# A change to a kernel

A Trainium2 kernel in raw Bass. Each change is traced through the code before it is run; then its result is given, and at the end why.

## The inputs

From the reference program:

~~~python
D_MODEL = 1024
BATCH = 1
SEQ = 256
DEPTH = 1
EPS = 1e-6
NEG_INF = -1e30
FORCE_BONUS = 1e4
NSA_HEADS = 8
NSA_KV_GROUPS = 2
NSA_HPG = NSA_HEADS // NSA_KV_GROUPS
NSA_HEAD_DIM = 64
CMP_BLOCK = 32
CMP_STRIDE = 16
CMP_HIDDEN = 128
SEL_BLOCK = 64
SEL_TOPK = 16
N_LOCAL_FORCED = 2
WINDOW = 512
SEL_Q_CHUNK = 64
Q_BLOCK = 128
MLA_HEADS = 8
MLA_Q_LORA = 256
MLA_KV_LORA = 128
MLA_NOPE_DIM = 64
MLA_ROPE_DIM = 32
MLA_V_DIM = 64
ROPE_THETA = 10000.0
PEER_HEADS = 8
PEER_N_KEYS = 128
PEER_N_EXPERTS = PEER_N_KEYS * PEER_N_KEYS
PEER_QUERY_DIM = 256
PEER_TOPK = 16
PEER_TOKEN_CHUNK = 256
NSA_Q_W = NSA_HEADS * NSA_HEAD_DIM
NSA_KV_W = NSA_KV_GROUPS * NSA_HEAD_DIM
NSA_GATE_W = 3 * NSA_HEADS
MLA_OUT_W = MLA_HEADS * MLA_V_DIM
IN_SPLITS = (NSA_Q_W, NSA_KV_W, NSA_KV_W, NSA_KV_W, NSA_KV_W, NSA_KV_W, NSA_KV_W, NSA_GATE_W,
             MLA_Q_LORA, MLA_KV_LORA, MLA_ROPE_DIM, D_MODEL, D_MODEL)
IN_WIDTH = sum(IN_SPLITS)
~~~

The reference program's inputs, by name, type and shape:

~~~text
x: float32 [1, 256, 1024]
positions: int32 [1, 256]
norm1_g: float32 [1, 1024]
w_in: float32 [1, 1024, 3768]
nsa_cmp_pos_k: float32 [1, 32, 64]
nsa_cmp_w1_k: float32 [1, 2048, 128]
nsa_cmp_w2_k: float32 [1, 128, 64]
nsa_cmp_pos_v: float32 [1, 32, 64]
nsa_cmp_w1_v: float32 [1, 2048, 128]
nsa_cmp_w2_v: float32 [1, 128, 64]
mla_q_norm_g: float32 [1, 256]
mla_kv_norm_g: float32 [1, 128]
mla_w_uq: float32 [1, 256, 768]
mla_w_ukv: float32 [1, 128, 1024]
w_branch_nsa: float32 [1, 512, 1024]
w_branch_mla: float32 [1, 512, 1024]
w_out: float32 [1, 1024, 1024]
norm2_g: float32 [1, 1024]
peer_w_query: float32 [1, 1024, 2048]
peer_sub_keys_1: float32 [1, 128, 128]
peer_sub_keys_2: float32 [1, 128, 128]
peer_expert_down: float32 [1, 16384, 1024]
peer_expert_up: float32 [1, 16384, 1024]
norm_f_g: float32 [1024]
~~~

## The kernel

This version passes the check below. Parts that the changes do not touch are left out, as marked.

~~~python
from contextlib import ExitStack
import numpy as np
import concourse.bass as bass
from concourse import mybir
F32 = mybir.dt.float32
U32 = mybir.dt.uint32
I32 = mybir.dt.int32
ALU = mybir.AluOpType
ACT = mybir.ActivationFunctionType
AXX = mybir.AxisListType.X
P = 128
DM = 1024
TOK = 256
NT = TOK // P
KC = DM // P
HD = 64
# ... lines 17 to 24 left out
LOWEST = -3e38
# ... lines 26 to 39 left out
MLA_W = 416
# ... lines 41 to 44 left out
        self.eng, self.sem, self.n, self.turn = eng, sem, 0, 0
# ... lines 46 to 54 left out
def bc(ap, dims):
    return bass.AP(ap.tensor, ap.offset, [list(ap.ap[0])] + [list(d) for d in dims])
# ... lines 57 to 65 left out
def block_program(nc, a, out):
    ctx = ExitStack()
    with ctx:
        def sb(name, words, dt=F32):
            return ctx.enter_context(nc.sbuf_tensor(name, [P, words], dt))
        def sem(name):
            return ctx.enter_context(nc.semaphore(name))
        region_q = sb("region_q", 16384)
        region_w = sb("region_w", 16384)
        x_sb = sb("x_sb", 2048)
        gates = sb("gates", 4096)
        xT = sb("xT", 2048)
        oT = sb("oT", 2048)
        dn_spare = sb("dn_spare", 1024)
        pool_bd = sb("pool_bd", 6400)
        ident = sb("ident", 128)
        skT = sb("skT", 256)
        g1c = sb("g1c", 8)
        g2c = sb("g2c", 8)
        gmc = sb("gmc", 3)
        stat = sb("stat", 64)
        io16 = sb("io16", 16)
        o_mla1 = sb("o_mla1", 512)
        banks = [ctx.enter_context(nc.psum_tensor(f"bank{i}", [P, 512], F32)) for i in range(4)]
        xn_ps = ctx.enter_context(nc.psum_tensor("xn_ps", [P, DM], F32))
        banks += [xn_ps[:, 0:512], xn_ps[:, 512:DM]]
        banks += [ctx.enter_context(nc.psum_tensor(f"bank{i}", [P, 512], F32)) for i in (6, 7)]
        def view(t, at, *dims):
            n = int(np.prod(dims))
            v = t[:, at:at + n]
            if len(dims) == 2:
                return v.rearrange("p (a b) -> p a b", a=dims[0])
            if len(dims) == 3:
                return v.rearrange("p (a b c) -> p a b c", a=dims[0], b=dims[1])
            return v
        xs = view(x_sb, 0, 2, 1024)
        gt = view(gates, 0, 2, 2048)
        xTv = view(xT, 0, 8, 256)
        gfb = view(xT, 0, 1024)
        oTv = view(oT, 0, 8, 256)
        win = [view(region_q, 4096 * b, 4096) for b in range(2)]
        xsum1, xsum2 = view(dn_spare, 0, 4, P), view(dn_spare, 512, 4, P)
        wsum1, wsum2 = view(x_sb, 0, 4, 256), view(x_sb, 1024, 4, 256)
        def chunk(c):
            return win[c % 2][:, 0:8 * CHUNKS[c][1]].rearrange("p (k n) -> p k n", k=KC)
        at = [8192]
        def in_q(*dims):
            v = view(region_q, at[0], *dims)
# ... lines 114 to 117 left out
        S_sb = [in_q(2, 256) for _ in range(2)]
        P_sb = [in_q(2, 256) for _ in range(2)]
        PT_sb = [in_q(512) for _ in range(2)]
        o_nsa = [in_q(512) for _ in range(2)]
        o_tmp = in_q(512)
        sk_in = o_tmp[:, 0:256]
        Sc = o_tmp[:, 256:512]
        assert at[0] <= 16384
        wq = view(region_q, 0, KC, 2048)
        wbn = view(region_w, 0, 4, 1024)
        wbm = view(region_w, 4096, 4, 1024)
        wo = view(region_w, 8192, KC, 1024)
        at[0] = 4096
        def in_w(*dims):
            v = view(region_w, at[0], *dims)
            at[0] += int(np.prod(dims))
            return v
        w_uqn = in_w(2, NH, HD)
        mlaT = in_w(3, 256)
        rope = in_w(2, 12, 32)
        w_uk = in_w(NH, HD)
        w_uq, w_ukv = view(region_w, 0, 2, NH * QKW), view(region_w, 2 * NH * QKW, NH, 2 * HD)
        w1 = [in_w(16, P) for _ in range(2)]
        kvc = [in_w(256) for _ in range(2)]
        kk = [[in_w(256) for _ in range(2)] for _ in range(2)]
        blk = [in_w(16, 32) for _ in range(2)]
        assert at[0] <= 14336
        km = view(region_w, 14336, 8, 256).rearrange("p (j e) n -> p j e n", e=2)
        at[0] = 2 * NH * QKW + NH * 2 * HD
        mla_tok = in_w(2, MLA_W)
        ropt = [in_w(12, 16) for _ in range(2)]
        trig = in_w(2, 2, 16)
        ang = in_w(5, 32)
# ... lines 151 to 157 stand in the diff
        at[0] = 0
        def in_b(*dims):
            v = view(pool_bd, at[0], *dims)
            at[0] += int(np.prod(dims))
            return v
        qT = in_b(4, 256)
        keyT = [in_b(256) for _ in range(2)]
        val = [in_b(2, P) for _ in range(2)]
# ... lines 166 to 169 left out
        nsag = sb("nsag", 48)
        kcT = sb("kcT", 32)
        biasC = sb("biasC", 256)
        maskC = sb("maskC", 32)
        blkmask = sb("blkmask", 8)
        PTc = sb("PTc", 256)
        coef = sb("coef", 64)
        sums = sb("sums", 56)
        mxs = sb("mxs", 8)
# ... lines 179 to 191 left out
        soft, cof = (in_b(STEPS * TOP) for _ in range(2))
# ... lines 193 to 197 left out
        top_i = sb("top_i", 32, U32)
        pos_i = sb("pos_i", 16, U32)
        ab_i = sb("ab_i", 32, U32)
        chosen = sb("chosen", STEPS * TOP, U32)
        pos_i32 = sb("pos_i32", 2, I32)
        x_in = [sem(f"x_in{t}") for t in range(2)]
        win_in = [sem(f"win_in{b}") for b in range(2)]
        win_q_in = sem("win_q_in")
        win0_in = [sem(f"win0_in{k}") for k in range(KC)]
        win1_in = [sem(f"win1_in{h}") for h in range(2)]
        g1_in = sem("g1_in")
        vec_in, mla_w_in, mla_w_packed, cmp_w_in, g2_in, sk_sem, pos_in = (sem(n) for n in (
            "vec_in", "mla_w_in", "mla_w_packed", "cmp_w_in", "g2_in", "sk_sem", "pos_in"))
        wbn_in, wbm_in, wo_in, wq_in, gf_in = (sem(n) for n in ("wbn_in", "wbm_in", "wo_in", "wq_in", "gf_in"))
        wq01_in = sem("wq01_in")
        kk_in, wo_late_in = sem("kk_in"), sem("wo_late_in")
        clear = sem("clear")
        id_ready, mask_ready, const_ready = sem("id_ready"), sem("mask_ready"), sem("const_ready")
# ... lines 216 to 222 stand in the diff
        mt_mm, mt_cp = sem("mt_mm"), sem("mt_cp")
        g_mm, g_act, g_dve, gate_ready = sem("g_mm"), sem("g_act"), sem("g_dve"), sem("gate_ready")
        xsum_ready, wsum_ready = sem("xsum_ready"), sem("wsum_ready")
        x_back = [sem(f"x_back{t}") for t in range(2)]
        j_mm = sem("j_mm")
# ... lines 228 to 232 left out
        hid_mm, hid_u, hid_t, hid_ready = sem("hid_mm"), sem("hid_u"), sem("hid_t"), sem("hid_ready")
# ... lines 234 to 254 left out
        own_dve, own_act, own_pool = sem("own_dve"), sem("own_act"), sem("own_pool")
        UNITS = [(kind, t, j) for kind in ("sel", "win", "mla") for t in range(2) for j in range(4)]
        def heads(kind, j):
            return (2 * j, 2 * j + 1) if kind == "mla" else (j, 4 + j)
        HALVES = (slice(0, HD), slice(HD, P))
# ... lines 260 to 265 left out
        def x_part(t, kh):
            return xTv[:, 4 * kh:4 * kh + 4, t * P:(t + 1) * P]
        def w_part(c, kh, nh):
            return chunk(4 + c)[:, 4 * kh:4 * kh + 4, 256 * nh:256 * nh + 256]
        def gate_part(c, t, nh):
            return gt[:, t, 512 * c + 256 * nh:512 * c + 256 * nh + 256]
# ... lines 272 to 275 left out
        def xt_bank(t, half):
            return ((2, 3), (0, 1))[t][half]
# ... lines 278 to 290 left out
            return table[:, bass.ds(s * TOP + k, 1)]
        def expert_bank(s, half):
            return 2 * tile_of(s) + half
        w_in = a["w_in"]
        tok_rows = [slice(t * P, (t + 1) * P) for t in range(2)]
# ... lines 296 to 301 stand in the diff
        RSTD, GELU_C2, GELU_S1, HALF = 18, 36, 38, 40
        def per_token(what, t):
            return stat[:, what + t:what + t + 1]
        cols = [slice(half * 512, (half + 1) * 512) for half in range(2)]
        def up_row(n, at=slice(0, DM)):
            low, slot, _ = up_place(n)
# ... lines 308 to 313 left out
        def _(sp):
            def load_chunk(c):
                c0, n = CHUNKS[c]
                if c == 0:
                    for k in range(KC):
                        sp.dma_start(chunk(0)[:, k, :], w_in[k * P:(k + 1) * P, c0:c0 + n]).then_inc(win0_in[k], 16)
                    return
                if c == 1:
                    for half in range(2):
                        sp.dma_start(chunk(1)[:, :, 256 * half:256 * (half + 1)],
# ... lines 324 to 329 left out
                if c != 3:
                    sp.dma_start(chunk(c), w_in[:, c0:c0 + n].rearrange("(k p) n -> p k n", p=P)).then_inc(win_in[c % 2], 16)
                    return
                pairs = chunk(c).rearrange("p k (j g c) -> p k j g c", j=4, g=2)
                for g in range(2):
                    for k in range(KC):
                        sp.dma_start(pairs[:, k, :, g, :], w_in[k * P:(k + 1) * P, 256 * g:256 * (g + 1)].rearrange(
                            "p (j c) -> p j c", j=4)).then_inc(win_q_in, 16)
            for t in range(2):
                sp.dma_start(xs[:, t, :], a["x"][tok_rows[t], :]).then_inc(x_in[t], 16)
            load_chunk(0)
            load_chunk(1)
            sp.wait_ge(win0_in[KC - 1], 16)
# ... lines 343 to 347 left out
            for c in range(2):
                sp.dma_start(w2kd[:, c * HD:(c + 1) * HD], a["w2k"]).then_inc(cmp_w_in, 16)
            sp.dma_start(w2v, a["w2v"]).then_inc(cmp_w_in, 16)
            for v in range(2):
                sp.wait_ge(a_cp, 3 + v)
                for g in range(2):
                    rows = slice(g * HD, (g + 1) * HD)
                    sp.dma_start(kk[v][g][0:HD, :], kvc[v][rows, :]).then_inc(kk_in, 16)
                    sp.dma_start(kk[v][g][HD:P, 0:TOK - 1], kvc[v][rows, 1:TOK]).then_inc(kk_in, 16)
# ... lines 357 to 374 left out
            for t in range(2):
                sp.dma_start(xs[:, t, :], a["x"][tok_rows[t], :]).then_inc(x_back[t], 16)
# ... lines 377 to 381 left out
            sp.dma_start(gfb, a["norm_f_g"].rearrange("(o n) -> o n", o=1).broadcast_to([P, DM])).then_inc(gf_in, 16)
            sp.wait_ge(out_ready, 1)
            sp.dma_start(out[tok_rows[0], :], xs[:, 0, :]).then_inc(out_sem, 16)
            for half in range(2):
                sp.wait_ge((out_ready, out_act)[half], (2, 1)[half])
                sp.dma_start(out[tok_rows[1], cols[half]], out1(half)).then_inc(out_sem, 16)
            sp.wait_ge(out_sem, 48)
        @block.gpsimd
        def _(pool):
            own = Steps(pool, own_pool)
            pool.dma_start(g1c[:, :], a["norm1_g"].rearrange("o (k p) -> p (o k)", p=P), allow_slow_non_contiguous=True).then_inc(g1_in, 16)
            pool.dma_start(g2c[:, :], a["norm2_g"].rearrange("o (k p) -> p (o k)", p=P), allow_slow_non_contiguous=True).then_inc(g2_in, 16)
            own.link(pool.memset(ident[:, :], 0.0))
            pool.affine_select(out=ident[:, :], in_=ident[:, :], compare_op=ALU.not_equal, fill=1.0, base=0,
                               pattern=[[-1, P]], channel_multiplier=1).then_inc(id_ready, 1)
            def rstd(dst, src, n):
                own.link(pool.tensor_scalar(out=dst, in0=src, scalar1=1.0 / n, scalar2=EPS, op0=ALU.mult, op1=ALU.add))
                return pool.tensor_tensor(out=dst, in0=dst, in1=stat[:, 63:64], op=ALU.pow)
            own.link(pool.memset(stat[:, 63:64], -0.5))
            for t in range(2):
                pool.wait_ge(ssq[t], 2)
                both = stat[:, 2 + t:3 + t]
                own.link(pool.tensor_scalar(out=both, in0=stat[:, t:t + 1], scalar1=stat[:, 12 + t:13 + t], scalar2=EPS, op0=ALU.add, op1=ALU.add))
                pool.tensor_tensor(out=both, in0=both, in1=stat[:, 63:64], op=ALU.pow).then_inc(rstd1, 1)
# ... lines 406 to 421 left out
            for h in range(NH - 1, -1, -1):
# ... lines 423 to 427 left out
                if h == 3:
                    for t in range(2):
                        for part, width in enumerate((256, 128)):
                            pool.wait_ge(ssq_mla, 2 * t + part + 1)
                            rstd(stat[:, 8 + 2 * t + part:9 + 2 * t + part], stat[:, 4 + 2 * t + part:5 + 2 * t + part], width).then_inc(rstd_mla, 1)
# ... lines 433 to 454 left out
                    last = pool.tensor_tensor(out=out_[:, k, :], in0=in0[:, k, :], in1=in1[:, k, :], op=op)
                return last
            pool.wait_ge(xt_cp, 4)
            add(xsum1, x_part(1, 0), x_part(1, 1)).then_inc(xsum_ready, 1)
            pool.wait_ge(xsum_ready, 1)
# ... lines 460 to 467 stand in the diff
                    pool.wait_ge(g_mm, PARTS * c - 2)
                add(wsum1, w_part(c, 0, 1), w_part(c, 0, 0), ALU.subtract).then_inc(wsum_ready, 1)
                pool.wait_ge(wsum_ready, 4 * c + 1)
                add(wsum2, w_part(c, 1, 1), wsum1, ALU.subtract).then_inc(wsum_ready, 1)
                add(w_part(c, 0, 1), w_part(c, 1, 1), w_part(c, 0, 1), ALU.subtract).then_inc(wsum_ready, 1)
# ... lines 473 to 479 left out
            def rstd_h(t):
                pool.wait_ge(ssq2, 2 * t + 2)
                own.link(pool.tensor_tensor(out=stat[:, 16 + t:17 + t], in0=stat[:, 32 + 2 * t:33 + 2 * t],
                                            in1=stat[:, 33 + 2 * t:34 + 2 * t], op=ALU.add))
                of_h = per_token(RSTD, t)
                own.link(rstd(of_h, stat[:, 16 + t:17 + t], DM))
# ... lines 486 to 533 left out
            for n in range(RING, STEPS * SLOTS):
                if n == SLOTS:
                    rstd_h(1)
                if n == 10 * SLOTS:
                    pool.wait_ge(ssq3, 1)
                    rstd(stat[:, 26:27], stat[:, 24:25], DM).then_inc(rstd3, 1)
                up(n)
                for _ in range(2):
# ... lines 542 to 545 left out
            own.link(pool.tensor_tensor(out=stat[:, 27:28], in0=stat[:, 28:29], in1=stat[:, 29:30], op=ALU.add))
            pool.tensor_tensor(out=stat[:, 27:28], in0=stat[:, 27:28], in1=stat[:, 63:64], op=ALU.pow).then_inc(rstd3, 1)
        @block.scalar
        def _(act):
            own = Steps(act, own_act)
            def copy(out_, in_, scale=1.0):
                return act.activation(out_, in_, ACT.Copy, scale=scale)
            for t in range(2):
# ... lines 554 to 577 stand in the diff
                               accum_out=stat[:, 4 + 2 * t:5 + 2 * t]).then_inc(ssq_mla, 1)
                act.activation(rope[:, t, 8:12, :], mla_tok[:, t, 256:384].rearrange("p (a b) -> p a b", a=4), ACT.Square,
                               accum_out=stat[:, 5 + 2 * t:6 + 2 * t]).then_inc(ssq_mla, 1)
            a_unit(2, kvc[0]).then_inc(a_cp, 1)
            a_unit(3, kvc[1]).then_inc(a_cp, 1)
            a_unit(4, keyT[0]).then_inc(a_cp, 1)
            for t in range(2):
                a_unit(5 + t, val[0][:, t, :]).then_inc(a_cp, 1)
            a_unit(7, keyT[1]).then_inc(a_cp, 1)
            for t in range(2):
                a_unit(8 + t, val[1][:, t, :], P)
                act.activation(nsag[:, t * 24:(t + 1) * 24], banks[6 + (8 + t) % 2][:, P:P + 24], ACT.Tanh, scale=0.5).then_inc(a_cp, 1)
# ... lines 590 to 596 stand in the diff
                for e, rows in enumerate(HALVES):
                    last = copy(dst[rows, 2 * n:2 * n + 2, e, :], pairs[rows], scale)
                last.then_inc(j_act, 1)
            act.wait_ge(clear, 1)
            for b in range(2):
# ... lines 602 to 606 left out
            for j in range(4):
                a_unit(10 + j, qT[:, j, :], scale=HD ** -0.5).then_inc(a_cp, 1)
            for t, b in enumerate((1, 4)):
                act.wait_ge(pe_mm, t + 1)
                src = banks[b][:, 0:384].rearrange("p (a b) -> p a b", a=3)
                for quad in range(4):
                    rows, e = slice(32 * quad, 32 * (quad + 1)), 1 - quad // 2
                    copy(qm[rows, quad % 2::2, e, tok_rows[t]], src[rows, 0:2, :], mla_scale)
                    last = copy(km[rows, quad % 2::2, e, tok_rows[t]], bc(src[rows, 2, 0:1], [[0, 2], [1, P]]))
                last.then_inc(pe_cp, 1)
            def gate_copy(c):
                act.wait_ge(g_mm, PARTS * c + 1)
                copy(gate_part(c, 1, 1), product(PARTS * c)).then_inc(g_act, 1)
            def gate_tanh(c):
                for t in (1, 0):
                    act.wait_ge(g_dve, 6 * c + 6 - t)
                    block_ = gt[:, t, 512 * c:512 * (c + 1)]
                    act.activation(block_, block_, ACT.Tanh, scale=0.5).then_inc(gate_ready, 1)
            gate_copy(0)
            act.wait_ge(hid_u, 1)
            act.activation(cmpw[:, 2, :], cmpw[:, 1, :], ACT.Tanh, scale=GELU_S).then_inc(hid_t, 1)
            act.wait_ge(kc_mm, 2)
            act.wait_ge(const_ready, 1)
            copy(kcT[0:HD, 0:16], banks[2][0:HD, 0:16])
            copy(kcT[HD:P, 16:32], banks[2][HD:P, 16:32]).then_inc(kc_cp, 1)
# ... lines 632 to 637 left out
            for n, (kind, t, j) in enumerate(UNITS):
# ... lines 639 to 641 left out
                for e, h in enumerate(heads(kind, j)):
                    act.wait_ge(s_max, 2 * n + e + 1)
                    at_sum = (n // 4) * 8 + h
                    act.activation(P_sb[n % 2][:, e, 0:K], S_sb[n % 2][:, e, 0:K], ACT.Exp,
                                   bias=mxs[:, 2 * (n % 2) + e:2 * (n % 2) + e + 1], scale=-1.0,
# ... lines 647 to 656 left out
            for b in range(4):
                act.wait_ge(ot_mm, b + 1)
                t, part = b % 2, b // 2
                copy(oTv[:, 4 * part:4 * part + 4, tok_rows[t]], banks[b][:, :].rearrange("p (a b) -> p a b", a=4)).then_inc(ot_cp, 1)
            def mergedT_copy(t):
                for half in range(2):
                    act.wait_ge(mg_mm, 2 * t + half + 1)
                    copy(xTv[:, 4 * half:4 * half + 4, tok_rows[t]],
                         banks[mg_bank(t, half)][:, :].rearrange("p (a b) -> p a b", a=4), 0.5).then_inc(mg_cp, 1)
            def square_h(t):
                for half in range(2):
                    act.wait_ge(h_ready, 2 * t + half + 1)
                    at_sum = 32 + 2 * t + half
                    act.activation(mla_gate(t, half), xs[:, t, cols[half]], ACT.Square, accum_out=stat[:, at_sum:at_sum + 1]).then_inc(ssq2, 1)
            def scaledT_copy(t):
                act.wait_ge(g2_in, 16)
                for half in range(2):
                    act.wait_ge(xt2_mm, 2 * t + half + 1)
                    for k in range(4):
                        last = copy(oTv[:, 4 * half + k, tok_rows[t]], banks[xt2_bank(t, half)][:, k * P:(k + 1) * P],
                                    g2c[:, 4 * half + k:4 * half + k + 1])
                    last.then_inc(xt2_cp, 1)
            def back_copy():
                for half in range(2):
                    act.wait_ge(back_mm, half + 1)
                    own.mark(copy(xn1[:, cols[half]], banks[xt2_bank(1, half)][:, :]))
            def fill_xn1():
                own.wait()
                act.wait_ge(dn_used, NH * SLOTS)
                for half in range(2):
                    copy(xn_ps[:, cols[half]], xn1[:, cols[half]]).then_inc(xn_in, 1)
            def first_query_copy():
                act.wait_ge(q_mm, 1)
                copy(q_T[:, 0:P], first_qT[0]).then_inc(qt_cp, 1)
            def query_copy(p):
                act.wait_ge(q_mm, p + 2)
                copy(q_tok, banks[6][:, 0:256]).then_inc(q_cp, 1)
            def queryT_copy(p):
                act.wait_ge(qt_mm, p)
                copy(q_T, banks[6][:, 256:512]).then_inc(qt_cp, 1)
            def softmax_exp(p):
                act.wait_ge(top_ready, p + 1)
                act.activation(of_step(soft, p), ts_v, ACT.Exp, bias=d_stat[:, 0:1], scale=per_token(RSTD, tile_of(p)),
                               accum_out=d_stat[:, 1:2]).then_inc(exp_ready, 1)
            def gelu_tanh(s):
                act.wait_ge(poly_ready, s + 1)
                act.activation(gel[:, 1, :], gel[:, 0, :], ACT.Tanh, scale=per_token(GELU_S1, tile_of(s))).then_inc(tanh_ready, 1)
            def diagonal(k, s):
# ... lines 705 to 708 left out
                act.activation(diag[:, k, :], ident[:, :], ACT.Copy, scale=of_slot(cof, s, k)).then_inc(diag_ready, 1)
# ... lines 710 to 720 left out
            for s in range(LAST):
# ... lines 722 to 730 left out
                if s == NH + 1:
                    act.wait_ge(hy_ready, 1)
                    act.activation(gt[:, 1, 0:DM], xs[:, 0, :], ACT.Square, accum_out=stat[:, 24:25]).then_inc(ssq3, 1)
# ... lines 734 to 746 left out
            act.activation(gt[:, 1, cols[0]], banks[expert_bank(LAST, 0)][:, :], ACT.Square, scale=float(DM ** -0.5),
                           accum_out=stat[:, 28:29]).then_inc(ssq3, 1)
            act.wait_ge(hg_ready, 1)
            act.wait_ge(rstd3, 2)
            copy(out1(1), out1(1), stat[:, 27:28]).then_inc(out_act, 1)
        @block.vector
# ... lines 753 to 785 stand in the diff
                dve.tensor_scalar(out=ang[:, 4, 16 * t:16 * t + 16], in0=ang[:, 0, 0:16], scalar1=stat[:, 30 + t:31 + t],
                                  scalar2=None, op0=ALU.mult).then_inc(own_dve, 1)
            own.n += 2
            dve.wait_ge(own_dve, own.n)
            two_pi = 2.0 * np.pi
# ... lines 791 to 804 left out
            for e in range(2):
                for k in range(2):
                    dve.tensor_copy(w_uqn[:, k, :, :].rearrange("p (j e) c -> p j e c", e=2)[:, :, 1 - e, :],
                                    w_uq[:, k, :].rearrange("p (j e c) -> p j e c", e=2, c=QKW)[:, :, e, 0:HD]).then_inc(mla_w_packed, 1)
                dve.tensor_copy(w_uk.rearrange("p (j e) c -> p j e c", e=2)[:, :, 1 - e, :],
                                w_ukv.rearrange("p (j e) c -> p j e c", e=2)[:, :, e, 0:HD]).then_inc(mla_w_packed, 1)
            dve.wait_ge(vec_in, 32)
            for t in range(2):
                dve.wait_ge(mt_mm, t + 1)
# ... lines 814 to 819 stand in the diff
                    dve.tensor_tensor(out=blk[v][:, :, 16 * g:16 * g + 15],
                                      in0=bc(kk[v][g][:, 0:1], [[2, 16], [16, 15]]),
                                      in1=bc(pos_row[:, v, 0:1], [[1, 16], [0, 15]]), op=ALU.add).then_inc(blk_ready, 1)
            dve.wait_ge(trig_ready, 1)
            dve.wait_ge(j_mm, 3)
            dve.wait_ge(ssq_mla, 4)
            for t in range(2):
                src = bc(mla_tok[:, t, 384:385], [[0, 4], [1, ROPE]])
# ... lines 828 to 834 left out
                cos = bc(trig[:, 0, t, 0:1], [[0, 12], [1, 16]])
                sin = bc(trig[:, 1, t, 0:1], [[0, 12], [1, 16]])
# ... lines 837 to 850 left out
            def gate_sum(q):
# ... lines 852 to 859 left out
                if i == 4:
                    at_ = 512 * c + 256
                    other = bass.AP(gates, at_, [[4096, P], [2048 - 256, 2], [1, 256]])
                    dve.tensor_tensor(out=gt[:, :, at_:at_ + 256], in0=bc(product(q), [[0, 2], [1, 256]]), in1=other, op=ALU.add).then_inc(g_dve, 1)
# ... lines 864 to 869 left out
            link(dve.tensor_copy(cmpw[:, 0, :], banks[5][:, 0:64]))
            link(dve.tensor_tensor(out=cmpw[:, 1, :], in0=cmpw[:, 0, :], in1=cmpw[:, 0, :], op=ALU.mult))
            link(dve.tensor_scalar(out=cmpw[:, 1, :], in0=cmpw[:, 1, :], scalar1=GELU_C, scalar2=1.0, op0=ALU.mult, op1=ALU.add))
            dve.tensor_tensor(out=cmpw[:, 1, :], in0=cmpw[:, 1, :], in1=cmpw[:, 0, :], op=ALU.mult).then_inc(hid_u, 1)
            gate_sum(3)
            dve.wait_ge(hid_t, 1)
            link(dve.scalar_tensor_tensor(out=cmpw[:, 3, :], in0=cmpw[:, 2, :], scalar=1.0, in1=cmpw[:, 0, :], op0=ALU.add, op1=ALU.mult))
            link(dve.tensor_scalar(out=cmpw[:, 4, :], in0=cmpw[:, 3, :], scalar1=0.5, scalar2=None, op0=ALU.mult))
            dve.tensor_copy(hvrep.rearrange("p (g j n) -> p g j n", g=2, j=4),
                            bc(cmpw[:, 4, 32:33], [[16, 2], [0, 4], [1, 16]])).then_inc(hid_ready, 1)
            gate_sum(4)
            dve.wait_ge(kc_cp, 1)
            dve.tensor_tensor(out=VBD.rearrange("p (h d) -> p h d", h=NH), in0=bc(banks[2][:, 64:65], [[0, NH], [1, HD]]),
                              in1=bc(blkmask[:, 0:1], [[1, NH], [0, HD]]), op=ALU.mult).then_inc(vbd_ready, 1)
            dve.wait_ge(a_cp, 10)
            link(dve.tensor_scalar(out=nsag[:, :], in0=nsag[:, :], scalar1=0.5, scalar2=0.5, op0=ALU.mult, op1=ALU.add))
            gate_sum(5)
            def heads_scaled(dst, src, scal):
                return dve.tensor_tensor(out=dst.rearrange("p (h d) -> p h d", h=NH), in0=src.rearrange("p (h d) -> p h d", h=NH),
                                         in1=bc(scal, [[1, NH], [0, HD]]), op=ALU.mult)
            for t in range(2):
# ... lines 891 to 895 left out
                dve.tensor_tensor(out=sc3, in0=sc3, in1=bc(coef[:, 32:33], [[1, NH], [0, 16]]), op=ALU.subtract).then_inc(sc_max, 1)
# ... lines 897 to 916 left out
            def combine(gi):
                kind, t, _ = UNITS[4 * gi]
# ... lines 919 to 931 left out
            for n in range(N + 3):
# ... lines 933 to 939 left out
                if n < N:
# ... lines 941 to 945 left out
                    for e, h in enumerate(heads(kind, j)):
                        bias = maskM[:, t * P:t * P + K] if kind == "mla" else biasN[:, h, t * P:t * P + K]
                        m = 2 * (n % 2) + e
                        dve.tensor_tensor_reduce(out=S_sb[n % 2][:, e, 0:K], in0=banks[e][:, 0:K], in1=bias,
                                                 scale=-1.0, scalar=-LOWEST, op0=ALU.add, op1=ALU.min, accum_out=mxs[:, m:m + 1]).then_inc(s_max, 1)
# ... lines 951 to 971 left out
            def scaledT_copy(half):
                dve.wait_ge(xt2_mm, half + 1)
                dve.tensor_tensor(out=oTv[:, 4 * half:4 * half + 4, tok_rows[0]],
                                  in0=banks[xt2_bank(0, half)][:, :].rearrange("p (a b) -> p a b", a=4),
                                  in1=bc(g2c[:, 4 * half:4 * half + 1], [[1, 4], [0, P]]), op=ALU.mult).then_inc(xt2_cp, 1)
# ... lines 977 to 1169 left out
            for s in range(2):
                for k in range(SLOTS):
# ... lines 1172 to 1194 left out
                    if s == 0 and k == SLOTS - 1:
                        for _ in picking:
# ... lines 1197 to 1253 left out
            dve.tensor_tensor_reduce(out=gt[:, 1, cols[1]], in0=xs[:, 1, cols[1]], in1=xs[:, 1, cols[1]], scale=1.0 / DM, scalar=EPS,
                                     op0=ALU.mult, op1=ALU.add, accum_out=stat[:, 29:30]).then_inc(ssq3, 1)
            dve.tensor_tensor(out=out1(1), in0=xs[:, 1, cols[1]], in1=gfb[:, cols[1]], op=ALU.mult).then_inc(hg_ready, 1)
# ... lines 1257 to 1259 left out
            dve.tensor_scalar(out=out1(0), in0=out1(0), scalar1=stat[:, 27:28], scalar2=None,
                              op0=ALU.mult).then_inc(out_ready, 1)
        @block.tensor
        def _(pe):
            idn = ident[:, :]
            def mm(out_, lhsT, rhs, start=True, stop=True):
                return pe.matmul(out_, lhsT, rhs, start=start, stop=stop)
# ... lines 1267 to 1283 stand in the diff
                if u >= 2:
                    pe.wait_ge(a_cp, u - 1)
                unit[0] += 1
                return banks[6 + u % 2]
            def transposed(w, rows):
                b = a_bank()
                for k in range(KC):
                    last = mm(b[:, 0:TOK], rows(w[:, k, :]), xTv[:, k, :], k == 0, k == KC - 1)
                return last.then_inc(a_mm, 1)
            def by_token(w, t, c0, n):
                b = a_bank()
                for k in range(KC):
                    last = mm(b[:, 0:n], xTv[:, k, tok_rows[t]], w[:, k, c0:c0 + n], k == 0, k == KC - 1)
# ... lines 1297 to 1300 left out
            def gate_step(upto):
                while gate_done[0] < upto:
                    q, k = gate_done[0] // FACTORS, gate_done[0] % FACTORS
                    c, i = q // PARTS, q % PARTS
                    if k == 0:
# ... lines 1306 to 1311 left out
                        if q < 2:
                            pe.wait_ge(a_cp, 13 + q)
# ... lines 1314 to 1319 left out
                    last = mm(product(q), left[:, k, :], right[:, k, :], k == 0, k == FACTORS - 1)
                    if k == FACTORS - 1:
                        last.then_inc(g_mm, 1)
                    gate_done[0] += 1
            for t in range(2):
# ... lines 1325 to 1336 stand in the diff
                transposed(chunk(1), lambda w, b=b: w[:, b * P:(b + 1) * P])
            for t in range(2):
                by_token(chunk(1), t, 384, P)
            for t in range(2):
                pe.wait_ge(mla_scaled, 2 * t + 2)
                for b in range(3):
                    last = tr(banks[2 + t][:, b * P:(b + 1) * P], mla_tok[:, t, b * P:(b + 1) * P])
                last.then_inc(mt_mm, 1)
            arrived(2)
            transposed(chunk(2), lambda w: w[:, 0:P])
            for t in range(2):
                by_token(chunk(2), t, P, P + 24)
            pe.wait_ge(sk_sem, 32)
            pe.wait_ge(mt_cp, 2)
            for n in range(2):
                last = tr(banks[3][:, n * P:(n + 1) * P], sk_in[:, n * P:(n + 1) * P])
            last.then_inc(sk_mm, 1)
            pe.wait_ge(mla_w_packed, 6)
            for b in range(2):
                for e in range(2):
                    pr = 2 * b + e
                    for k in range(2):
                        last = mm(banks[b][:, e * 256:(e + 1) * 256], w_uqn[:, k, 2 * pr:2 * pr + 2, :].rearrange("p h c -> p (h c)"), mlaT[:, k, :], k == 0, k == 1)
                last.then_inc(j_mm, 1)
            for t in range(2):
                for k in range(2):
                    last = mm(banks[4][:, t * 256:(t + 1) * 256], mlaT[:, k, tok_rows[t]], w_uq[:, k, :].rearrange("p (h c) -> p h c", h=NH)[:, :, HD:QKW], k == 0, k == 1)
            last.then_inc(j_mm, 1)
            for n, b in enumerate((5, 2)):
                for e in range(2):
                    pr = 2 * n + e
                    last = mm(banks[b][:, e * 256:(e + 1) * 256], w_uk[:, 2 * pr:2 * pr + 2, :].rearrange("p h c -> p (h c)"), mlaT[:, 2, :])
                last.then_inc(j_mm, 1)
            for t, b in enumerate((3, 0)):
                if t == 1:
                    pe.wait_ge(j_act, 1)
                else:
                    pe.wait_ge(sk_cp, 1)
                mm(banks[b][:, :], mlaT[:, 2, tok_rows[t]], w_ukv[:, :, HD:2 * HD]).then_inc(j_mm, 1)
            pe.wait_ge(win_q_in, 16 * 2 * KC)
            for j in range(4):
                transposed(chunk(3), lambda w, j=j: w[:, j * P:(j + 1) * P])
            for t, b in enumerate((1, 4)):
# ... lines 1380 to 1382 left out
                for c in range(3):
                    last = tr(banks[b][:, c * P:(c + 1) * P], rope[:, t, 4 * c:4 * c + 4, :].rearrange("p a b -> p (a b)"))
# ... lines 1385 to 1388 left out
            for v in range(2):
                for l in range(16):
                    last = mm(banks[5][:, 32 * v:32 * v + 32], w1[v][:, l, :], blk[v][:, l, :], l == 0, l == 15)
# ... lines 1392 to 1397 left out
            mm(banks[2][:, 0:32], w2kd, cmpw[:, 4, 0:32]).then_inc(kc_mm, 1)
            mm(banks[2][:, 64:128], hvrep, w2v).then_inc(kc_mm, 1)
# ... lines 1400 to 1402 left out
            for t in range(2):
# ... lines 1404 to 1406 left out
                for j in range(4):
                    last = mm(by_group[:, :, j, :], qT[:, j, tok_rows[t]], kcT[:, :].rearrange("p (g n) -> p g n", g=2))
# ... lines 1409 to 1411 left out
            for t in range(2):
                pe.wait_ge(pc_ready, t + 1)
                tr(banks[3][:, t * P:(t + 1) * P], Sc[:, t * P:(t + 1) * P]).then_inc(ptc_mm, 1)
# ... lines 1415 to 1417 left out
            for t in range(2):
                pe.wait_ge(ptc_cp, t + 1)
                mm(banks[4 + t][:, :], PTc[:, t * P:(t + 1) * P], VBD).then_inc(oc_mm, 1)
            def scores(n):
# ... lines 1422 to 1427 left out
                for e, rows in enumerate(HALVES):
                    if kind == "mla":
                        q_part, k_part = qm[:, j, 1 - e, tok_rows[t]], km[:, j, 1 - e, 0:K]
# ... lines 1431 to 1471 left out
            pe.wait_ge(a_cp, 14)
# ... lines 1473 to 1705 left out
~~~

## The check

Each version is built for the chip and then run in the instruction-level simulator with its race detector on. The run must end, and the outputs must be finite and agree with the reference within bounds. A version can fail by a data race, a semaphore race, a deadlock, NaN or inf, wrong values, a read of memory that it has not written, or a refusal by the build. The simulator fills memory that was never written with NaN and refuses most reads of bytes that still belong to an earlier tile.

## Change 1, to the kernel above

~~~diff
--- before.py
+++ after.py
@@ -151,7 +151,8 @@
         pos_row = in_w(2, 16)
         assert at[0] <= 4096
         w2kd, w2v, hvrep = sb("w2kd", P)[:, :], sb("w2v", HD)[:, :], sb("hvrep", P)[:, :]
-        cmpw = view(sb("cmpw", 320), 0, 5, 64)
+        cmpw_sb = sb("cmpw", 320)
+        cmpw, pos_nat = view(cmpw_sb, 0, 5, 64), view(cmpw_sb, 0, 2, P)[0:16]
         ring_dn = [gates[:, 0:1024], gates[:, 1024:2048], dn_spare[:, :], view(pool_bd, 5376, 1024)]
         ring_dn += [view(region_w, 1024 * r, 1024) for r in range(4)]
         ring_up = view(region_w, 4096, RING, 1024)
@@ -216,7 +217,7 @@
         sk_mm, sk_cp = sem("sk_mm"), sem("sk_cp")
         rstd1, rstd_mla, rstd2, rstd3 = (sem(n) for n in ("rstd1", "rstd_mla", "rstd2", "rstd3"))
         ssq = [sem(f"ssq_x{t}") for t in range(2)]
-        xn_ready, xn_act = sem("xn_ready"), sem("xn_act")
+        xr_cp, posv_in, rt_mm = sem("xr_cp"), sem("posv_in"), sem("rt_mm")
         xt_mm, xt_cp = sem("xt_mm"), sem("xt_cp")
         a_mm, a_cp = sem("a_mm"), sem("a_cp")
         ssq_mla, mla_scaled = sem("ssq_mla"), sem("mla_scaled")
@@ -296,6 +297,7 @@
         def mla_gate(t, half):
             return gt[:, t, DM + half * 512:DM + (half + 1) * 512]
         xn1 = gt[:, 1, 0:DM]
+        raw = [gt[:, t, 0:DM].rearrange("p (k n) -> p k n", k=KC) for t in range(2)]
         def out1(half):
             return gt[:, 1, DM + half * 512:DM + (half + 1) * 512]
         first_qT = [banks[6][:, 0:P], banks[7][:, 256:256 + P]]
@@ -460,8 +462,7 @@
             add(xsum2, xsum1, x_part(0, 0), ALU.subtract).then_inc(xsum_ready, 1)
             pool.wait_ge(xsum_ready, 2)
             add(xsum4, x_part(0, 1), xsum2, ALU.subtract).then_inc(xsum_ready, 1)
-            pool.wait_ge(xn_ready, 2)
-            pool.wait_ge(xn_act, 2)
+            pool.wait_ge(xt_mm, 4)
             for c in range(4):
                 pool.wait_ge(win_in[c % 2], 16 * (2 + c // 2 - c % 2))
                 if c > 0:
@@ -554,24 +555,20 @@
                 act.wait_ge(x_in[t], 16)
                 act.activation(gt[:, t, DM + 512:2 * DM], xs[:, t, 512:DM], ACT.Square, scale=float(DM ** -0.5),
                                accum_out=stat[:, 12 + t:13 + t]).then_inc(ssq[t], 1)
-            for t in range(2):
-                act.wait_ge(rstd1, t + 1)
-                copy(gt[:, t, 512:DM], xs[:, t, 512:DM], stat[:, 2 + t:3 + t]).then_inc(xn_act, 1)
             act.dma_start(gmc[:, 0:2], a["mla_q_norm_g"].rearrange("o (k p) -> p (o k)", p=P), allow_slow_non_contiguous=True).then_inc(vec_in, 16)
             act.dma_start(gmc[:, 2:3], a["mla_kv_norm_g"].rearrange("o (k p) -> p (o k)", p=P), allow_slow_non_contiguous=True).then_inc(vec_in, 16)
             act.dma_start(pos_i32[:, :], a["positions"].rearrange("o (t p) -> p (o t)", p=P), allow_slow_non_contiguous=True).then_inc(pos_in, 16)
             for n, name in enumerate(("sub_keys_1", "sub_keys_2")):
                 act.dma_start(sk_in[:, n * P:(n + 1) * P], a[name]).then_inc(sk_sem, 16)
             for v, name in enumerate(("pos_k", "pos_v")):
-                for half in range(2):
-                    act.dma_start(pos_row[half * HD:(half + 1) * HD, v, :],
-                                   a[name].rearrange("(l h) d -> h d l", h=2)[half], allow_slow_non_contiguous=True).then_inc(pos_in, 16)
+                act.dma_start(pos_nat[:, v, :], a[name].rearrange("(l h) d -> l (h d)", h=2)).then_inc(posv_in, 16)
             def a_unit(u, dst, cols=None, scale=1.0):
                 act.wait_ge(a_mm, u + 1)
                 w = cols or dst.shape[-1]
                 return copy(dst, banks[6 + u % 2][:, 0:w], scale)
             for t in range(2):
-                a_unit(t, mla_tok[:, t, :]).then_inc(a_cp, 1)
+                act.wait_ge(rstd1, t + 1)
+                a_unit(t, mla_tok[:, t, :], scale=stat[:, 2 + t:3 + t]).then_inc(a_cp, 1)
             act.wait_ge(a_cp, 2)
             for t in range(2):
                 act.activation(rope[:, t, 0:8, :], mla_tok[:, t, 0:256].rearrange("p (a b) -> p a b", a=8), ACT.Square,
@@ -590,7 +587,8 @@
             act.wait_ge(ang_ready, 1)
             act.activation(trig[:, :, :, :], view_trig_in(ang), ACT.Sin).then_inc(trig_ready, 1)
             act.wait_ge(sk_mm, 1)
-            copy(skT[:, :], banks[3][:, 0:256]).then_inc(sk_cp, 1)
+            copy(skT[:, :], banks[3][:, 0:256])
+            copy(pos_row, banks[3][:, 256:288].rearrange("p (v l) -> p v l", v=2)).then_inc(sk_cp, 1)
             mla_scale = float(np.float32(QKW ** -0.5))
             def by_rows(dst, b, n, scale=1.0):
                 pairs = banks[b][:, :].rearrange("p (a b) -> p a b", a=2)
@@ -753,33 +751,37 @@
         def _(dve):
             own = Steps(dve, own_dve)
             link = own.link
-            def normed_half(t):
-                dve.wait_ge(rstd1, t + 1)
-                dve.tensor_scalar(out=gt[:, t, 0:512], in0=xs[:, t, 0:512], scalar1=stat[:, 2 + t:3 + t], scalar2=None,
-                                  op0=ALU.mult).then_inc(xn_ready, 1)
-            def normedT_copy(t, half):
+            def rawT_copy(t, half):
                 dve.wait_ge(xt_mm, 2 * t + half + 1)
-                dve.tensor_tensor(out=xTv[:, 4 * half:4 * half + 4, tok_rows[t]],
+                dve.tensor_tensor(out=raw[t][:, 4 * half:4 * half + 4, :],
                                   in0=banks[xt_bank(t, half)][:, :].rearrange("p (a b) -> p a b", a=4),
-                                  in1=bc(g1c[:, 4 * half:4 * half + 1], [[1, 4], [0, P]]), op=ALU.mult).then_inc(xt_cp, 1)
-            for t in range(2):
+                                  in1=bc(g1c[:, 4 * half:4 * half + 1], [[1, 4], [0, P]]), op=ALU.mult).then_inc(xr_cp, 1)
+            def normedT(t, half):
+                dve.wait_ge(rt_mm, t + 1)
+                dve.wait_ge(xr_cp, 2 * t + half + 1)
+                dve.tensor_tensor(out=xTv[:, 4 * half:4 * half + 4, tok_rows[t]], in0=raw[t][:, 4 * half:4 * half + 4, :],
+                                  in1=bc(banks[4 + t][:, 0:1], [[0, 4], [1, P]]), op=ALU.mult).then_inc(xt_cp, 1)
+            def square_x(t):
                 dve.wait_ge(x_in[t], 16)
                 dve.tensor_tensor_reduce(out=gt[:, t, DM:DM + 512], in0=xs[:, t, 0:512], in1=xs[:, t, 0:512], scale=1.0 / DM, scalar=0.0,
                                          op0=ALU.mult, op1=ALU.add, accum_out=stat[:, t:t + 1]).then_inc(ssq[t], 1)
-            normed_half(0)
+            square_x(0)
             dve.wait_ge(g1_in, 16)
-            normedT_copy(0, 0)
-            normed_half(1)
-            normedT_copy(0, 1)
             for half in range(2):
-                normedT_copy(1, half)
+                rawT_copy(0, half)
+            square_x(1)
+            for half in range(2):
+                rawT_copy(1, half)
+            for t in range(2):
+                for half in range(2):
+                    normedT(t, half)
             for t in range(2):
                 dve.wait_ge(rstd_mla, 2 * t + 2)
                 dve.tensor_scalar(out=mla_tok[:, t, 0:256], in0=mla_tok[:, t, 0:256], scalar1=stat[:, 8 + 2 * t:9 + 2 * t],
                                   scalar2=None, op0=ALU.mult).then_inc(mla_scaled, 1)
                 dve.tensor_scalar(out=mla_tok[:, t, 256:384], in0=mla_tok[:, t, 256:384], scalar1=stat[:, 9 + 2 * t:10 + 2 * t],
                                   scalar2=None, op0=ALU.mult).then_inc(mla_scaled, 1)
-            dve.wait_ge(pos_in, 80)
+            dve.wait_ge(pos_in, 16)
             dve.wait_ge(const_ready, 1)
             link(dve.tensor_copy(stat[:, 30:32], pos_i32[:, :]))
             for t in range(2):
@@ -814,6 +816,7 @@
                 dve.tensor_tensor(out=mlaT[:, :, tok_rows[t]], in0=banks[2 + t][:, 0:384].rearrange("p (a b) -> p a b", a=3),
                                   in1=bc(gmc[:, 0:1], [[1, 3], [0, P]]), op=ALU.mult).then_inc(mt_cp, 1)
             dve.wait_ge(kk_in, 8 * 16)
+            dve.wait_ge(sk_cp, 1)
             dve.wait_ge(mask_ready, 17)
             for v in range(2):
                 for g in range(2):
@@ -1267,17 +1270,16 @@
             def tr(out_, in_):
                 return pe.transpose(out_, in_, idn)
             pe.wait_ge(id_ready, 1)
-            def running(n):
-                for _ in range(n):
-                    mm(banks[0][:, 0:P], idn, idn)
-            def normedT(t):
+            def rawT(t):
+                pe.wait_ge(x_in[t], 16)
                 for half in range(2):
-                    pe.wait_ge((xn_ready, xn_act)[half], t + 1)
                     for k in range(4):
-                        last = tr(banks[xt_bank(t, half)][:, k * P:(k + 1) * P], gt[:, t, (4 * half + k) * P:(4 * half + k + 1) * P])
+                        last = tr(banks[xt_bank(t, half)][:, k * P:(k + 1) * P], xs[:, t, (4 * half + k) * P:(4 * half + k + 1) * P])
                     last.then_inc(xt_mm, 1)
-            running(6)
-            normedT(0)
+            def rstdT(t):
+                pe.wait_ge(rstd1, t + 1)
+                tr(banks[4 + t][:, 0:P], bc(stat[:, 2 + t:3 + t], [[0, P]])).then_inc(rt_mm, 1)
+            rawT(0)
             unit = [0]
             def a_bank():
                 u = unit[0]
@@ -1325,12 +1327,16 @@
                 b = a_bank()
                 for k in range(KC):
                     if t == 0 and k == 4:
-                        normedT(1)
-                    pe.wait_ge(xt_cp, 2 * t + k // 4 + 1)
+                        rawT(1)
+                    pe.wait_ge(xr_cp, 2 * t + k // 4 + 1)
                     if t == 0:
                         pe.wait_ge(win0_in[k], 16)
-                    last = mm(b[:, 0:MLA_W], xTv[:, k, tok_rows[t]], chunk(0)[:, k, :], k == 0, k == KC - 1)
+                    last = mm(b[:, 0:MLA_W], raw[t][:, k, :], chunk(0)[:, k, :], k == 0, k == KC - 1)
                 last.then_inc(a_mm, 1)
+                if t == 0:
+                    for of in range(2):
+                        rstdT(of)
+            pe.wait_ge(xt_cp, 4)
             for b in range(3):
                 if b % 2 == 0:
                     pe.wait_ge(win1_in[b // 2], 16)
~~~

### Trace

1. Hunks in order.
 - Buffers: `cmpw_sb` (320 words) gets a second view `pos_nat`, partitions 0-15, words 0-255.
 - Semaphores: `xn_ready` and `xn_act` go; `xr_cp`, `posv_in` and `rt_mm` come.
 - `raw[t]` names `gt[:, t, 0:DM]` as [P, 8, 128].
 - Pool: the two xn waits become `xt_mm` >= 4.
 - ACT: the normalising copies go; pos DMAs target `pos_nat` with `posv_in`; units 0 and 1 get a scale; `pos_row` is copied from `banks[3][:, 256:288]`.
 - DVE: `rawT_copy`, `normedT` and `square_x`; `pos_in` threshold 80 becomes 16; a `sk_cp` wait is added.
 - PE: warm-up matmuls go; `rawT` and `rstdT` come; the first projection reads `raw`; a wait on `xt_cp` 4 is added.

2. `rawT(0)` waits `x_in[0]` 16 and `id_ready`, then transposes `xs` into banks 2 and 3, with `xt_mm` reaching 2. `rawT(1)` runs inside unit 0 at k = 4 into banks 0 and 1, with `xt_mm` reaching 4. Nothing printed used those banks earlier except the removed `running`. DVE's `rawT_copy` waits `xt_mm` 1, 2, 3 and 4 in turn, so it never reads a bank that is still being filled for that half.

3. Can the new PE/DVE order deadlock? Unit 0 at k = 0 needs `xr_cp` 1, and at k = 4 needs 2; both come from `rawT_copy(0, *)`, which need only `xt_mm` 1 and 2 and `g1_in`. After unit 0, `rstdT(1)` needs `rstd1` 2, so `ssq[1]` 2, from ACT's square and DVE's `square_x(1)`, which follows `rawT_copy(0, 1)`. Unit 1 needs `xr_cp` 3 and 4, whose `xt_mm` 3 and 4 were issued at k = 4 of unit 0. `normedT` then finds `rt_mm` 1 and 2. The chain has no cycle.

4. Operands of `normedT`: in0 is `raw` in SBUF, in1 is `banks[4 + t][:, 0:1]` broadcast, in PSUM. That is one PSUM tensor input, and the Trainium skill's PSUM page forbids only two. The input of `rstdT` is `stat[:, 2 + t]` with step 0 over 128 columns, so its transpose gives row m, column p = rstd[p] in every partition. That is the per-token factor wanted along the free dimension. The read of `raw` after its own engine's write is held by `dve.wait_ge(xr_cp, 2 * t + half + 1)`.

5. Is the deferred scale right for `mla_tok`? The product of `raw[t][:, k, :]` (with g1 applied) and `chunk(0)` has tokens on partitions, and `a_unit(t, ..., scale=stat[:, 2 + t:3 + t])` multiplies each token by its rstd after `rstd1` t + 1. The algebra matches the old form. Banks 6 and 7 hold the two units, disjoint from banks 4 and 5.

6. Reuse of `xs` by `wsum1` and `wsum2` on Pool. Readers of `xs` are the PE transposes, covered by `pool.wait_ge(xt_mm, 4)`, and the squares on ACT and DVE, covered by Pool's own `pool.wait_ge(ssq[t], 2)` for both t. The removed waits have no other printed client. Reuse of `raw` by the gate products comes after g products, which PE issues after `pe.wait_ge(xt_cp, 4)` and after its own reads of `raw` in unit 1. DVE's reads are done by `xt_cp` 4. Banks 4 and 5 are rewritten by PE later, also behind that wait.

7. `pos_in`: one DMA of 16 remains, matching the new threshold. The old total was 16 + 4 * 16 = 80, so four increments moved away. The two pos DMAs now give `posv_in` 32. Each source becomes [16, 128] and each destination is `pos_nat[:, v, :]`, also [16, 128].

8. Who reads `pos_nat`, and who waits `posv_in`? Both names are new, so unchanged lines, printed or left out, cannot use them. In the diff `posv_in` appears at its creation and in `.then_inc(posv_in, 16)`; `pos_nat` at its definition and as the DMA destination. PE's printed block reads `pe.wait_ge(sk_sem, 32)`, `pe.wait_ge(mt_cp, 2)`, two `tr` of `sk_in` into columns 0:256, and `last.then_inc(sk_mm, 1)`, followed directly by `pe.wait_ge(mla_w_packed, 6)`. No transpose of `pos_nat` into columns 256:288 exists.

9. What does ACT then copy from `banks[3][:, 256:288]`? `rawT(0)` half 1 filled columns 0:512, then the mla loop for t = 1 wrote `banks[2 + t][:, b * P:(b + 1) * P]`, with b = 2 covering columns 256:384. So the bytes are written and finite: the transposed kv latent of the first 32 tokens of tile 1. `pos_row` receives those instead of the position embeddings, and `blk` is built from them. This would be wrong in the compressed keys and values, without NaN or an unwritten read. The copy itself is ordered: `sk_mm` before, `sk_cp` after, and PE's next write to bank 3 waits `sk_cp` 1. DVE reads `pos_row` behind its new `sk_cp` wait.

10. Do the unawaited DMAs collide with anything? They write partitions 0-15, words 0-255 of `cmpw_sb`: `pos_nat[:, 0, :]` is words 0-127 and `pos_nat[:, 1, :]` words 128-255. DVE later runs `dve.tensor_copy(cmpw[:, 0, :], banks[5][:, 0:64])`, words 0-63 on all partitions, then writes words 64-127; ACT writes words 128-191 and DVE words 192-255. The same bytes therefore have two writers.

11. Does another wait order them? `sk_sem` 32 covers the `sk_in` DMAs, which are issued earlier on the ACT queue; it counts none of the pos transfers. `pos_in` 16 covers only `pos_i32`. ACT's later increments show that the DMAs were issued. The Trainium skill's DMA page says completion is not FIFO per issuing engine and that the data has landed only after the full count on the DMA's own semaphore. No printed line waits for a later transfer on that queue. The DMA write of `pos_nat[:, 0, :]` and the DVE write of `cmpw[:, 0, :]` stay unordered on every schedule, although the time between them is long.

12. Weighing. The scheme of raw transposes and late rstd holds on every traced path. The position path is incomplete, because no consumer and no wait exist. Faults follow: the unordered DMA/DVE writes of `cmpw_sb`, which a race detector should report at the first `cmpw` write, and wrong `pos_row` values, seen only when outputs are compared at the end. The race is met first. Should the detector not pair those writes, the wrong values would remain. The forecast is a data race.

Verdict before the run: it fails with a data race (chance of passing: 3 in 100).

### Result

The version failed with a data race.

~~~text
RaceCondition: Single-core race (core 0)
WRITE(cmpw) without proper synchronization with prior op WRITE(cmpw) that updates posv_in to 16, but this WRITE only waited on posv_in >= 0. The prior op is SDMA packets on HWDGE queue of Activation (qActDynamicHW) engines 0,1,2,3,4,5,6,7,8,9,10,11,12,13,14,15 (#5 on engine 0).
Prior Instruction I-2587 : ACT DMACopy out=[dt.float32@cmpw_set:[[320, 16], [1, 128]]] in=[dt.float32@in_pos_k_set:[[128, 16], [1, 128]]] queue=qActDynamicHW mode=Copy oob_is_err=True cce_op=AluOpType.bypass single_packet=False ant_dge_precooked=True  update:S[posv_in]+=16
Current Instruction I-3612 : DVE TensorCopy wait:S[hid_mm]>=1 out=[dt.float32@cmpw_set:[[320, 128], [1, 64]]] in=[dt.float32@xn_ps_set+512:[[1024, 128], [1, 64]]]  update:S[own_dve]++1
~~~

## Trying a fix

Steps 8, 10 and 11 hold: I-2587 is the `pos_k` load into `cmpw` that raises `posv_in` to 16, and I-3612 is the DVE copy, which waited on it at 0. PE must wait for both loads, 32, and transpose `pos_nat` before `sk_mm`, which also mends step 9's values.

~~~diff
--- before.py
+++ after.py
@@ -1357,4 +1357,7 @@
             for n in range(2):
                 last = tr(banks[3][:, n * P:(n + 1) * P], sk_in[:, n * P:(n + 1) * P])
+            pe.wait_ge(posv_in, 32)
+            for v in range(2):
+                last = pe.transpose(banks[3][:, 256 + 16 * v:272 + 16 * v], pos_nat[:, v, :], ident[0:16, 0:16])
             last.then_inc(sk_mm, 1)
             pe.wait_ge(mla_w_packed, 6)
~~~

Each [16, 128] source yields [128, 16], filling columns 256:288 in the order that `pos_row` expects. `mt_cp` 2 already frees those columns. The DVE write follows through `sk_mm`, `sk_cp` and `hid_mm`, after both loads and PE reads. No wait cycle appears, since ACT issues the loads before its units. The remaining risks are the small identity slice at build and a fault in left-out lines that the race hid; both look small. Chance of passing: 88 in 100.

The patched version passed the check.

The pass confirms that the race is gone and that the outputs agree with the reference; the patched version was not run on a chip. The patch cures the fault: the full count is awaited and the staged bytes are read. It gives up no part of the change, and only puts `sk_mm`, the PE work after it, and the work of the other engines that waits for these, behind the two loads. Wait and transposes were tested together, not singly.

## Why change 1 failed

The rule comes from the message and from the Trainium skill's DMA page: a DMA's bytes have landed only at its full semaphore count. Before the change the position loads wrote `pos_row` itself, not `cmpw_sb`, and DVE waited for all of them with `dve.wait_ge(pos_in, 80)`.

On a chip a late DMA could overwrite `cmpw`; the long gap makes that unlikely but orders nothing (not run). Without the transposes `pos_row` would receive old `mla_tok` columns from bank 3 every time, so a chip would return wrong values too (not run).

The trace in hindsight. The forecast was right. Step 10 decided it, with steps 8 and 11. The recount agrees: 16 + 4 * 16 = 80 before, 16 now, and 32 on `posv_in`. The result settles step 12's doubt whether the detector pairs the two writes. It leaves the stale `pos_row` of step 9 unshown, since the run stopped at the race; the patched version supplies the transposes and passes, so that fault was never seen alone. Steps 8 and 11 rest on no left-out line for `posv_in` and `pos_nat`, because both names are new in the change.

To carry over. When a change gives a DMA a new semaphore and a staging view inside an existing buffer, find the wait for its full count and the instruction that reads the staged bytes, then check that the buffer's next writer is ordered behind both.
